# A change to a kernel

A Trainium2 kernel in raw Bass. Each change is traced through the code before it is run; then its result is given, and at the end why.

## The inputs

From the reference program:

~~~python
D_MODEL = 1024
BATCH = 1
SEQ = 256
DEPTH = 1
CTX_LEN = 256
GRID_W = 64
EPS = 1e-6
HG_HEADS = 4
HG_DK = 128
HG_DV = 128
HG_KDIM = HG_HEADS * HG_DK
HG_WIDTH = HG_HEADS * HG_DV
CHUNK = 32
HY_WIDTH = 512
HY_SHORT = 3
HY_EMB = 33
HY_FILTER_HIDDEN = 64
HY_FILTER_SCALE = 0.05
HY_DECAY_TARGET = 1e-2
HY_FAST_PCT = 0.3
HY_SLOW_PCT = 1.5
SPLIT_POINTS = (HG_KDIM, 2 * HG_KDIM, 3 * HG_KDIM, 3 * HG_KDIM + HG_WIDTH,
                3 * HG_KDIM + 2 * HG_WIDTH, 3 * HG_KDIM + 2 * HG_WIDTH + 3 * HY_WIDTH)
IN_WIDTH = 3 * HG_KDIM + 2 * HG_WIDTH + 3 * HY_WIDTH + 2 * D_MODEL
N_GROUPS = 4
EXPERTS_PER_GROUP = 8
TOP_K = 2
D_EXPERT = 512
F32 = jnp.float32
DEPTH_2 = 2
N_RET_HEADS = 4
RET_HEAD_DIM = 128
N_GLA_HEADS = 4
GLA_KEY_DIM = 64
GLA_VAL_DIM = 128
GLA_GATE_RANK = 16
GLA_GATE_NORM = 16.0
D_FF = 4 * D_MODEL
CHUNK_2 = 64
ROPE_BASE = 10000.0
LN2 = 0.6931471805599453
RET_W = N_RET_HEADS * RET_HEAD_DIM
GLA_K = N_GLA_HEADS * GLA_KEY_DIM
MIX_W = RET_W + GLA_V
def setup_inputs(seed=0):
    out = dict(first_inputs(seed))
    for name, value in second_inputs(seed + 1).items():
        if name != "x":
            out[name + "_2"] = value
    return out
def setup_inputs(seed=0):
    import zlib
    import numpy as np
    out = dict(_drawn_inputs(seed))
    spreads = {}
    factors = {'ctx': 8.0,
     'c_ctx': 8.0,
     'ada_b': 3.046,
     'norm1_g': 3.208,
     'hgrn_lb': 4.907,
     'hgrn_norm_g': 6.71,
     'hy_conv_b': 8.0,
     'hy_filt_b1': 3.816,
     'hy_filt_freq1': 5.273,
     'hy_filt_freq2': 6.138,
     'moe_router_g_b': 28.287,
     'moe_router_e_b': 24.729,
     'norm1_g_2': 4.085,
     'gla_gate_b_2': 3.722,
     'gla_norm_g_2': 8.0,
     'norm2_g_2': 4.344,
     'final_g_2': 2.712,
     'norm2_g': 2.979}
    for name, (base, spread) in spreads.items():
        noise = np.random.default_rng([zlib.crc32(name.encode()), seed]).standard_normal(out[name].shape)
        drawn = base * np.exp(spread * noise) if base else spread * noise
        out[name] = jnp.asarray(drawn.astype(out[name].dtype))
    for name, factor in factors.items():
        out[name] = (out[name] * factor).astype(out[name].dtype)
    return out
~~~

## The kernel

This version passes the check below. Parts that the changes do not touch are left out, as marked.

~~~python
from contextlib import ExitStack
import numpy as np
import concourse.bass as bass
from concourse import mybir
F32 = mybir.dt.float32
F32R = mybir.dt.float32r
BF16 = mybir.dt.bfloat16
I32 = mybir.dt.int32
ALU = mybir.AluOpType
ACT = mybir.ActivationFunctionType
AX = mybir.AxisListType
P = 128
D = 1024
KT = D // P
# ... lines 15 to 33 left out
RING = 4
MRING = 6
# ... lines 36 to 117 left out
def build(nc, T, out):
    ctx = ExitStack()
    with ctx:
        def sb(name, shape, dt=F32):
            return ctx.enter_context(nc.sbuf_tensor(name, shape, dt))
        sems = {}
        def S(name):
            if name not in sems:
                sems[name] = ctx.enter_context(nc.semaphore(name))
            return sems[name]
# ... lines 128 to 139 left out
        AR = 25600
        with ExitStack() as once:
            def shared(name, shape, dt=F32):
                return once.enter_context(nc.sbuf_tensor(name, shape, dt))
            ring = [shared(f"ring{s}", [P, KT * 512]) for s in range(RING)]
# ... lines 145 to 147 left out
        ring_r = [sb(f"ring_low{s}", [P, KT * 512], F32R) for s in range(RING)]
        Xr = sb("X_r", [P, KT, 2 * L], F32R)
        Hl = sb("H_low", [P, KT, 2 * L], F32R)
        ar_r = sb("arena_r", [P, AR], F32R)
        ps = [ctx.enter_context(nc.psum_tensor(f"bank{b}", [P, 512], F32))[:, :] for b in range(8)]
# ... lines 153 to 155 left out
        full = [ctx.enter_context(nc.semaphore(f"full{s}")) for s in range(MRING)]
        used = S("ring_used")
# ... lines 158 to 164 left out
        def AR3(off, a, b):
            return ar_r[:, off:off + a * b].rearrange("p (a b) -> p a b", a=a)
# ... lines 167 to 171 left out
        MLP0 = L0 + 18
        L1 = MLP0 + 32
        MLP1 = L1 + 18
# ... lines 175 to 184 left out
        def slot(n):
            return ring[n % RING][:, :]
        def arrived(n):
            return 16 * (n // RING + 1) - (0 if n < MOE else 16 * (NMOE // RING - NMOE // MRING))
        def low(n):
            return ring_r[n % RING][:, :]
        def as_cols(n, w=512, slot=slot):
            return slot(n)[:, 0:KT * w].rearrange("p (k n) -> p k n", k=KT)
        def as_rows(n, slot=slot):
            return slot(n).rearrange("p (k n) -> p k n", k=4)
        E5 = 8328 + 3 * 4096
        def eslot(c):
            s = c % MRING
            return ring[s][:, :] if s < RING else H[:, :, :].rearrange("p k n -> p (k n)") if s == 4 else A(E5, 4096)
        def by_blocks(row, half):
            return row.rearrange("t (k p) -> t k p", k=KT)[:, :, half * 64:(half + 1) * 64]
        def earrived(c, turns=0):
            return 16 * (c // MRING + 1 + (MOE // RING if c % MRING < RING else 0)) + turns
# ... lines 203 to 206 left out
        def _(sp):
            def load(n, src, dst, loop=None):
                if loop is not None or n >= RING:
                    sp.wait_ge(used, (0 if loop is None else loop) + (n - RING + 1))
                sp.dma_start(dst, src).then_inc(full[n % RING], 16)
            for n in range(RING):
# ... lines 213 to 220 left out
            load(MERGE, rows(T["w_proj_a"], 0, 512), as_rows(MERGE))
            load(MERGE + 1, rows(T["w_proj_b"], 0, 512), as_rows(MERGE + 1))
# ... lines 223 to 225 left out
            def expert(c, name, e, turns=None):
                if c < 4 and turns is None:
                    sp.wait_ge(used, MOE + c - RING + 1)
# ... lines 229 to 232 left out
                else:
                    sp.wait_ge(used, MOE + c - MRING + 1 + (0 if turns is None else turns))
                k = 4 if name == "moe_w_down" else KT
                sp.dma_start(eslot(c).rearrange("p (k n) -> p k n", k=k), T[name][e].rearrange("(p k) n -> p k n", p=P))\
                    .then_inc(full[c % MRING], 16)
# ... lines 238 to 255 left out
            with sp.If(more > 0):
                sp.wait_ge(used, MOE + NMOE)
                with sp.Fori(0, more) as q:
                    with sp.Fori(0, NX) as e:
                        for m, (name, view) in enumerate((("moe_w_gate", as_cols), ("moe_w_up", as_cols), ("moe_w_down", as_rows))):
# ... lines 261 to 264 left out
            for l, first, mlp in ((0, L0, MLP0), (1, L1, MLP1)):
                for j in range(7):
                    load(first + 2 * j, cols(T["w_in_2"][l], j * 512, 512), as_cols(first + 2 * j))
                load(first + 14, cols(T["w_in_2"][l], 7 * 512, 2 * RANK), as_cols(first + 14, 2 * RANK))
                for j in range(2):
                    load(first + 16 + j, cols(T["w_out_2"][l], j * 512, 512), as_cols(first + 16 + j))
                with sp.Fori(0, 4) as i:
                    n = mlp
                    per = 8 if l == 0 else 4
                    for h in range(2):
# ... lines 275 to 281 left out
                        load(n, src, as_rows(n), i * per)
# ... lines 283 to 311 left out
        W0h = [ar_r[:, 8192:12288], ar_r[:, 18432:22528]]
# ... lines 313 to 346 left out
        PICK = ar_r[:, 8072:8072 + L]
        WSL = A(7048, 1)
        YSh, YSl = ar_r[:, 10376:10376 + D], ar_r[:, 11400:11400 + D]
# ... lines 350 to 377 left out
        GQM, GQD = GT1, GLg
        GKE = [A3(0, 2, 512), A3(4096, 2, 512)]
        GKM = [A3(18848, 2, 512), A3(5120, 2, 512)]
        GKN = [A3(20896, 4, L), A3(19872, 4, L)]
        GST = [A(o, 768).rearrange("p (n t v) -> p n t v", n=3, t=2) for o in (21920, 1024)]
        GSC = [A3(22944, 16, P), A3(2048, 16, P)]
        GEND = [et[:, 32:40], et[:, 40:48]]
        GOQ = A3(4096, 4, 512)
        OUT_BANK = (6, 7, 2, 3, 0, 1, 2, 3)
        def side_of(l, h, side):
            return (2 * h + side, 2 * h + side) if l == 0 else (2 * RT_H + h, h)
        HA = A3(0, 4, 512)
        HAl = AR3(0, 4, 512)
# ... lines 391 to 396 stand in the diff
        def mlp_chunks(l, u, m, i):
            per = (4, 2)[l]
            return (MLP0, MLP1)[l] + per * u + (per - 1) * m, i * (32 if l == 0 else 16), i * 2 * per, per
        def phase_end(eng, name, wait=True):
# ... lines 401 to 406 stand in the diff
            tiles = [0]
            def mm(o, l, r, start=True, stop=True, inc=None):
                ins = nc.tensor.matmul(o, l, r, start=start, stop=stop, skip_group_check=True)
                if inc is not None:
                    ins.then_inc(S(inc), 1)
                elif pend[0]:
                    ins.then_inc(used, pend[0])
                    pend[0] = 0
                return ins
            def mm3(o, w, x, start, stop, inc=None):
                mm(o, w[0], x[0], start, False)
                mm(o, w[0], x[1], False, False)
                mm(o, w[1], x[0], False, stop, inc)
# ... lines 420 to 423 left out
            def flush():
                if pend[0]:
                    pe.drain().then_inc(used, pend[0])
                    pend[0] = 0
            def chunk_in(n, turns=0):
                pe.wait_ge(full[n % RING], arrived(n) + turns)
            def chunk_used(slots=1):
                flush()
# ... lines 432 to 474 left out
            flush()
# ... lines 476 to 484 left out
            flush()
# ... lines 486 to 488 left out
            flush()
# ... lines 490 to 492 left out
            flush()
# ... lines 494 to 496 left out
            for j, c in enumerate(WIN_ORDER[:8]):
# ... lines 498 to 502 left out
                if j < 4:
# ... lines 504 to 507 left out
                    wh, wl = W0h[j % 2].rearrange("p (k n) -> p k n", k=KT), as_cols(n, slot=low)
                else:
                    chunk_in(n)
                if j == 0:
                    o = [tile_bank() for nt in range(2)]
                    for k in range(KT):
# ... lines 514 to 516 left out
                        for nt in range(2):
                            t = slice(nt * P, (nt + 1) * P)
                            mm3(o[nt], (wh[:, k, t], wl[:, k, t]), (Hp[:, k, :], Hl[:, k, :]), k == 0, k == KT - 1,
                                "tile_done" if k == KT - 1 else None)
                    pe.wait_ge(S("filt_sin"), 2 + 2)
                for nt in range(2 if j == 0 else 0, 4):
                    o = tile_bank()
                    t = slice(nt * P, (nt + 1) * P)
                    for k in range(KT):
                        done = "tile_done" if k == KT - 1 else None
                        if c == 3:
                            mm3(o, (Hp[:, k, t], Hl[:, k, t]), (wh[:, k, :], wl[:, k, :]), k == 0, k == KT - 1, done)
                        elif j < 4:
                            mm3(o[:, 0:wide], (wh[:, k, t], wl[:, k, t]), (Hp[:, k, 0:wide], Hl[:, k, 0:wide]), k == 0, k == KT - 1, done)
# ... lines 531 to 537 left out
            flush()
            phase_end(pe, "projected")
            def gate_tile(j, nt):
# ... lines 541 to 543 left out
                for k in range(KT):
                    mm(o[:, 0:L], as_cols(n)[:, k, nt * P:(nt + 1) * P], HX[:, k, :], k == 0, k == KT - 1,
                       "tile_done" if k == KT - 1 else None)
            for b in (4, 5):
                mm(ps[b], SC[:, 0, :], SC[:, 0:4, :], True, False)
            for d in range(2):
# ... lines 550 to 573 left out
                for bi in range(2):
# ... lines 575 to 577 left out
                    for j in range(4):
                        r = slice(32 * j, 32 * j + 32)
# ... lines 580 to 597 left out
                if d == 0:
# ... lines 599 to 601 left out
                    flush()
# ... lines 603 to 639 left out
            flush()
# ... lines 641 to 649 left out
            for nt in range(KT):
# ... lines 651 to 653 left out
                for side, Y in ((0, OS), (1, YB)):
                    for k in range(4):
                        mm(o[:, side * L:(side + 1) * L], as_rows(MERGE + side)[:, k, nt * P:(nt + 1) * P], Y[:, k, :], k == 0, k == 3,
                           "merge_mm" if (side, k) == (1, 3) else None)
            pe.drain().then_inc(used, 1)
            pe.drain().then_inc(used, 1)
# ... lines 660 to 707 left out
            def rows(cu, b, turns=0):
                pe.wait_ge(full[cu % MRING], earrived(cu, turns))
                pe.wait_ge(full[(cu + 1) % MRING], earrived(cu + 1, turns))
# ... lines 711 to 715 left out
            def expert(i, u):
# ... lines 717 to 734 left out
                pe.wait_ge(full[du % MRING], earrived(du, i * 16))
                w = eslot(du).rearrange("p (k n) -> p k n", k=4)
                for nb in range(2):
                    s = slice(nb * 512, (nb + 1) * 512)
                    if nb and more2:
                        pe.wait_ge(S("hg_ready"), e + 3)
                    for k in range(FT):
                        half = slice(CAP * (k % 2), CAP * (k % 2 + 1))
                        mm(ps[6 + nb][half, :], HID[:, k, :], w[:, k, s], k < 2, k >= FT - 2, inc="down" if k == FT - 1 else None)
                chunk_used()
                for nb in range(2):
                    s = slice(nb * 512, (nb + 1) * 512)
# ... lines 747 to 759 left out
            flush()
# ... lines 761 to 765 left out
            flush()
            pe.wait_ge(S("passes_known"), 1)
            more = pe.value_load(npass[0:1, 0:1])
            with pe.If(more > 0):
                pe.drain().then_inc(S("over_begun"), 1)
                with pe.Fori(0, more) as q:
                    with pe.Fori(0, NX) as e:
# ... lines 773 to 786 left out
                        for nb in range(2):
                            for k in range(FT):
                                mm(ps[6 + nb][0:CAP, :], HID[:, k, :], as_rows(2)[:, k, nb * 512:(nb + 1) * 512], k == 0, k == FT - 1,
# ... lines 790 to 800 left out
                    tr(ps[4 + k // 2][:, (k % 2) * L + tb * P:(k % 2) * L + (tb + 1) * P], NAT[:, tb, k * P:(k + 1) * P],
                       "tokens_turned" if (k % 2, tb) == (1, 1) else None)
            for k in range(KT):
                pe.wait_ge(S("squares"), 8 * 3 + k + 1)
                mm(ps[0][:, 0:L], ones, H[:, k, 0:L], k == 0, k == KT - 1)
                if k == 0:
                    pe.wait_ge(S("pool_ready"), 10)
                mm(ps[1][:, 0:L], FIN2[:, k, :], H[:, k, 0:L], k == 0, k == KT - 1, "sum_ready" if k == KT - 1 else None)
            phase_end(pe, "experts")
            ncall = 4
            for l, first, mlp in ((0, L0, MLP0), (1, L1, MLP1)):
                W = 2 * L if l == 0 else L
                for j in range(7):
# ... lines 814 to 819 stand in the diff
                            pe.wait_ge(S("h_split"), 8 + 16 * l + k + 1)
                            for nt in range(4):
                                c = slice(nt * P, (nt + 1) * P)
                                mm3(o[nt][:, 0:W], (wh[:, k, c], wl[:, k, c]), (Hh[:, k, 0:W], Hl[:, k, 0:W]), k == 0, k == KT - 1,
                                    "tile_done" if k == KT - 1 else None)
                    elif j in (2, 5):
                        for tb in range(4):
                            o = tile_bank()
                            c = slice(tb * P, (tb + 1) * P)
                            for k in range(KT):
                                mm3(o, (Hh[:, k, c], Hl[:, k, c]), (wh[:, k, :], wl[:, k, :]), k == 0, k == KT - 1,
                                    "tile_done" if k == KT - 1 else None)
                    else:
                        for nt in range(4):
                            wide = 2 * L if j == 1 or (j == 4 and nt >= 2) else W
                            o = tile_bank()
                            c = slice(nt * P, (nt + 1) * P)
                            for k in range(KT):
                                mm3(o[:, 0:wide], (wh[:, k, c], wl[:, k, c]), (Hh[:, k, 0:wide], Hl[:, k, 0:wide]), k == 0, k == KT - 1,
                                    "tile_done" if k == KT - 1 else None)
                    chunk_used(2)
                    if j == 2:
                        flush()
# ... lines 843 to 848 left out
                n = first + 14
                chunk_in(n + 1)
                wh, wl = as_cols(n + 1, 32, slot=low), as_cols(n, 32, slot=low)
                o = tile_bank()
                for k in range(KT):
                    mm3(o[0:32, :], (wh[:, k, :], wl[:, k, :]), (Hh[:, k, :], Hl[:, k, :]), k == 0, k == KT - 1,
                        "tile_done" if k == KT - 1 else None)
                chunk_used(2)
                flush()
# ... lines 858 to 866 left out
                def variance(h, bank):
                    pe.wait_ge(S("r_sq"), 4 * l + h + 1)
                    mm(ps[bank][:, 0:W], ones, OQ[:, h, 0:W], inc="r_var")
# ... lines 870 to 911 left out
                def g_scores(d):
                    g = 2 * l + d
                    pe.wait_ge(S("gq_ready"), 2 * g + 1)
                    for ch in range(nx):
                        for h in range(4):
                            r = slice(64 * (h % 2), 64 * (h % 2) + 64)
# ... lines 918 to 922 left out
                def g_updates(d):
                    pe.wait_ge(S("gk_out"), 2 * (2 * l + d + 1))
                    for n, ch in enumerate(order[d][:3]):
                        for h in range(4):
                            r = slice(64 * (h % 2), 64 * (h % 2) + 64)
# ... lines 928 to 934 left out
                def g_inter(d):
                    for n, ch in enumerate(order[d]):
# ... lines 937 to 939 left out
                        for h in range(4):
                            r = slice(64 * (h % 2), 64 * (h % 2) + 64)
# ... lines 942 to 959 left out
                w_out = [as_cols(first + 16 + j) for j in range(2)]
                def out_tile(t, ks):
                    for k in ks:
                        mm(ps[OUT_BANK[t]][:, 0:W], w_out[t // 4][:, k, (t % 4) * P:(t % 4 + 1) * P], YT[:, k, 0:W], k == 0, k == KT - 1,
                           "w_out_mm" if k == KT - 1 else None)
                def g_sum(h):
# ... lines 966 to 968 left out
                    mm(ps[4 + h % 2][:, 0:W], ones, GOQ[:, h, 0:W], inc="g_sum")
                g_sum(0)
                g_sum(1)
                chunk_in(first + 16)
# ... lines 973 to 982 left out
                for t in range(2, KT):
                    if t == 4:
                        chunk_in(first + 17)
# ... lines 986 to 990 left out
                    for k in ((0,), (1, 2), (3,), (4,), (5,), (6,))[t - 2]:
                        stat(ncall, k, W)
                stat(ncall, KT - 1, W)
                ncall += 1
                phase_end(pe, f"l{l}_out")
                def mlp_pair(i):
                    n = mlp
                    turns = i * (32 if l == 0 else 16)
                    for u in range(2):
                        j = i * 2 + u
                        pe.wait_ge(S("w1_split"), 16 * l + 2 * j + 2)
                        opening, closing = [isinstance(i, int) and (i, u) == at for at in ((0, 0), (3, 1))]
                        def hid(nt, k):
                            c = slice(nt * P, (nt + 1) * P)
                            mm3(ps[nt][:, 0:W], (W1h_cols[:, k, c], as_cols(n, slot=low)[:, k, c]), (Hh[:, k, 0:W], Hl[:, k, 0:W]),
                                k == 0, k == KT - 1, "hid_mm" if k == KT - 1 else None)
# ... lines 1007 to 1035 stand in the diff
                            if closing and nt >= 2:
                                stat(ncall, nt - 2, W)
# ... lines 1038 to 1048 stand in the diff
                phase_end(pe, f"l{l}_mlp")
        @block.scalar
        def _(act):
            A_ = nc.scalar.activation
            own = [0]
            tiles = [0]
            done = [0]
            def link(ins):
                own[0] += 1
                ins.then_inc(S("act_own"), 1)
                act.wait_ge(S("act_own"), own[0])
            def rsqrt(o, i, n):
                link(A_(o, i, ACT.Ln, scale=1.0 / n, bias=vec("eps")))
# ... lines 1062 to 1070 left out
            def shifted(b, which, halves, to=None):
                for k in range(KT):
                    for s in halves:
                        done[0] += 1
                        act.wait_ge(S("scaled"), done[0])
                        c = slice(s * L, (s + 1) * L)
                        A_((H if to is None else to)[:, k, c], H[:, k, c], ACT.Identity, bias=mod[:, b, 24 * which + k, s:s + 1])\
                            .then_inc(S("normed"), 1)
            def tile():
                t = tiles[0]
                tiles[0] += 1
                act.wait_ge(S("tile_done"), t + 1)
                return ps[(t + 1) % 4]
            def take(o, i, f=ACT.Copy, **kw):
                A_(o, i, f, **kw).then_inc(S("tile_free"), 1)
            def ada_rows(g, bank, row, ncols=512):
                act.wait_ge(S("ada_rows"), g + 1)
                A_(mrow[row][:, 0:ncols], ps[bank][:, 0:ncols], ACT.Copy).then_inc(S("ada_rows_out"), 1)
# ... lines 1089 to 1108 left out
            for k in range(KT):
# ... lines 1110 to 1114 left out
                if k == 3:
                    for ft in range(4):
                        act.wait_ge(S("filt_mm"), 4 + ft + 1)
                        A_(KS[:, ft, :], ps[(0, 3, 5, 4)[ft]][:, :], ACT.Copy).then_inc(S("filt_sin"), 1)
# ... lines 1119 to 1167 left out
            for d in range(2):
# ... lines 1169 to 1172 left out
                for j in range(4):
                    act.wait_ge(S("turned"), 4 * d + j + 1)
                    o = (KDN, KEN)[j // 2][:, (j % 2) * 4:(j % 2) * 4 + 4, :]
                    A_(o, ps[j][:, :].rearrange("p (a b) -> p a b", a=4), ACT.Copy).then_inc(S("turned_out"), 1)
                phase_end(act, "scan_f" if d == 0 else "scan_b")
            for b in range(2):
                v = ps[4 + b][:, :].rearrange("p (a b) -> p a b", a=2)
                A_(OS[:, 2 * b:2 * b + 2, :], v, ACT.Copy)
# ... lines 1181 to 1193 left out
            for tb in range(2):
                act.wait_ge(S("tokens_turned"), tb + 1)
                A_(UN[:, tb, :], ps[4 + tb][:, :], ACT.Copy).then_inc(S("un_ready"), 1)
# ... lines 1197 to 1207 left out
            for b in range(4):
                act.wait_ge(S("tokens_turned"), 2 + b + 1)
                A_(by_blocks(HB[:, 0, b // 2, :], b % 2), ps[b][:, :].rearrange("t (p k) -> t k p", k=KT), ACT.Copy).then_inc(S("h_natural"), 1)
            for tb in range(TB):
                act.wait_ge(S("h_rest"), 2 * tb + 2)
                A_(HB[:, 1, tb, :], HN[:, tb, :], ACT.Copy).then_inc(S("h_natural"), 1)
# ... lines 1214 to 1220 left out
            def gathered_out(b, e):
                act.wait_ge(S("gathered"), e + 1)
                A_(HGs[b], ps[7][:, :].rearrange("p (a b) -> p a b", a=KT), ACT.Copy).then_inc(S("hg_ready"), 1)
            def rows_out(e):
                act.wait_ge(S("row_sums"), e + 1)
                A_(UG.rearrange("s (k p) -> s k p", k=FT), ps[4][:, :].rearrange("s (p k) -> s k p", k=FT), ACT.Copy).then_inc(S("rows_out"), 1)
            def expert(i, u):
# ... lines 1228 to 1234 left out
                for nb in range(2):
                    act.wait_ge(S("down"), 2 * e + nb + 1)
                    A_(YSh[:, nb * 512:(nb + 1) * 512], ps[6 + nb][:, :], ACT.Copy, scale=WSL).then_inc(S("ys_high"), 1)
# ... lines 1238 to 1250 left out
            with act.If(more > 0):
                with act.Fori(0, more) as q:
                    with act.Fori(0, NX) as e:
                        g = q * NX + e
                        act.wait_ge(S("over_gathered"), g + 1)
                        A_(HG, ps[4][:, :], ACT.Copy).then_inc(S("over_gather_out"), 1)
# ... lines 1257 to 1259 left out
                        A_(YS[0:CAP, 0:512], ps[6][0:CAP, :], ACT.Copy)
                        act.wait_ge(S("over_weights"), g + 1)
                        A_(YS[0:CAP, 512:1024], ps[7][0:CAP, :], ACT.Copy).then_inc(S("over_out"), 1)
            act.wait_ge(S("experts_done"), 1)
            for nb in range(2):
                for tb in range(TB):
                    A_(NAT[:, tb, nb * 512:(nb + 1) * 512], ps[2 * tb + nb][:, :], ACT.Copy).then_inc(S("h_natural"), 1)
# ... lines 1267 to 1278 left out
            for l in range(LAYERS):
                W = 2 * L if l == 0 else L
# ... lines 1281 to 1290 left out
                for j in range(8):
                    for nt in range(1 if j == 7 else 4):
                        o = tile()
                        if j == 0:
                            take(RQ[:, nt, 0:W], o[:, 0:W], scale=float(P) ** -0.5)
# ... lines 1296 to 1299 left out
                        elif j == 3:
                            take(YT[:, nt, 0:W], o[:, 0:W], ACT.Silu)
                        elif j == 4 and nt < 2:
                            take(GQ[:, nt, 0:W], o[:, 0:W], scale=float(GL_K) ** -0.5)
# ... lines 1304 to 1307 left out
                        elif j == 6:
                            take(YT[:, 4 + nt, 0:W], o[:, 0:W], ACT.Silu)
# ... lines 1310 to 1317 left out
                def keys_out(h):
                    act.wait_ge(S("rk_turned"), l * RT_H + h + 1)
                    A_(RKN[h % 2], ps[4][:, 0:2 * P].rearrange("p (a b) -> p a b", a=2), ACT.Copy).then_inc(S("rk_out"), 1)
                def state_out(h):
                    act.wait_ge(S("r_state"), l * RT_H + h + 1)
                    A_(RST[h % 2], ps[4][:, L:2 * L].rearrange("p (a b) -> p a b", a=2), ACT.Copy).then_inc(S("r_state_out"), 1)
                def head_square(h):
                    act.wait_ge(S("r_head"), l * RT_H + h + 1)
                    A_(OQ[:, h, 0:W], ps[h][:, 0:W], ACT.Square).then_inc(S("r_sq"), 1)
                def head_inverse(h, bank):
                    act.wait_ge(S("r_var"), l * RT_H + h + 1)
                    rsqrt(OQ[:, h, 0:W], ps[bank][:, 0:W], P).then_inc(S("r_inverse"), 1)
# ... lines 1330 to 1348 left out
                def gate_keys(d):
                    for b in range(2):
                        act.wait_ge(S("gk_turned"), 2 * (2 * l + d) + b + 1)
                        A_(GKN[d][:, 2 * b:2 * b + 2, :], ps[(6, 4)[d] + b][:, :].rearrange("p (a b) -> p a b", a=2), ACT.Copy)\
# ... lines 1353 to 1382 left out
                for h in range(4):
                    act.wait_ge(S("g_out"), 4 * l + h + 1)
                    A_(GOQ[:, h, 0:W], ps[h][:, 0:W], ACT.Square).then_inc(S("g_sq"), 1)
                for h in range(4):
                    act.wait_ge(S("g_sum"), 4 * l + h + 1)
                    rsqrt(GOQ[:, h, 0:W], ps[4 + h % 2][:, 0:W], P).then_inc(S("g_inverse"), 1)
                phase_end(act, f"l{l}_att")
                def high_w1(n):
                    for a in range(2):
                        s = slice(2048 * a, 2048 * (a + 1))
                        A_(W1h[:, s], slot(n)[:, s], ACT.Copy).then_inc(S("w_high"), 1)
                n = (MLP0, MLP1)[l]
                act.wait_ge(full[n % RING], arrived(n))
                high_w1(n)
                for k in range(KT):
                    act.wait_ge(S("w_out_added"), 8 * l + k + 1)
                    square(k, W).then_inc(S("squares"), 1)
                phase_end(act, f"l{l}_out")
                mean_root(4 + 2 * l, W)
                shifted(1 + l, 1, (0, 1) if l == 0 else (0,), Hh)
                def mlp_pair(i):
                    for u in range(2):
                        if not (isinstance(i, int) and u == 0):
                            n, turns, chunks, back = mlp_chunks(l, u, 0, i)
                            act.wait_ge(full[n % RING], arrived(n) + turns)
                            act.wait_ge(used, n - back + 1 + chunks)
                            high_w1(n)
                        n, turns, chunks, back = mlp_chunks(l, u, 1, i)
                        act.wait_ge(full[n % RING], arrived(n) + turns)
                        act.wait_ge(used, n - back + 1 + chunks)
                        A_(W2h, slot(n), ACT.Copy).then_inc(S("w_high"), 1)
                        for nt in range(4):
                            n = 32 * l + (i * 2 + u) * 4 + nt + 1
                            act.wait_ge(S("hid_mm"), n)
                            A_(HA[:, nt, 0:W], ps[nt][:, 0:W], ACT.Relu).then_inc(S("hid_relu"), 1)
                            act.wait_ge(S("hid_relu"), n)
                            A_(HAh[:, nt, 0:W], HA[:, nt, 0:W], ACT.Square)
                            A_(HA[:, nt, 0:W], HA[:, nt, 0:W], ACT.Square).then_inc(S("hid_square"), 1)
                        if (l, u) == (0, 1):
                            ada_rows(7 + i, 7, 0, ADA_COLS)
                mlp_pair(0)
                with act.Fori(1, 4) as i:
                    mlp_pair(i)
                tables()
# ... lines 1427 to 1432 stand in the diff
        @block.gpsimd
        def _(pool):
            G = nc.gpsimd
            def bring(dst, src, sem):
                pool.dma_start(dst, src).then_inc(S(sem), 16)
            tall = lambda a: a.rearrange("(k p) n -> p k n", p=P)
            bring(vecs[:, :], T["vecs"], "vecs_in")
            bring(base[:, :], T["base"], "base_in")
            bring(f_z[0:33, :], T["hy_z"], "filter_in")
            bring(f_w1[0:33, :], T["hy_filt_w1"], "filter_in")
            bring(f_w2[0:64, :], T["hy_filt_w2"], "filter_in")
            bring(f_w3[0:64, :], T["hy_filt_w3"], "filter_in")
# ... lines 1445 to 1448 left out
            for j in range(2):
                n = win(j)
                pool.wait_ge(full[n % RING], arrived(n))
                if j:
                    pool.wait_ge(S("filt_mm"), 8)
                for a in range(2):
                    s = slice(2048 * a, 2048 * (a + 1))
                    G.tensor_copy(W0h[j][:, s], slot(n)[:, s]).then_inc(S("pool_ready"), 1)
                    pool.wait_ge(S("pool_ready"), 4 * j + 2 * a + 1)
                    G.tensor_tensor(low(n)[:, s], slot(n)[:, s], W0h[j][:, s].bitcast(F32), ALU.subtract).then_inc(S("pool_ready"), 1)
            phase_end(pool, "filters")
            pool.wait_ge(S("tile_done"), 16)
# ... lines 1461 to 1470 left out
            for tb in range(TB):
                pool.wait_ge(S("h_natural"), 4 + tb + 1)
                i = G.tensor_tensor(HB[:, 2, tb, :], HN[:, tb, :], HB[:, 1, tb, :], ALU.subtract)
            i.then_inc(S("pool_ready"), 1)
            pool.wait_ge(S("sum_ready"), 3)
            for k in range(KT):
                i = G.tensor_scalar(FIN2[:, k, :], ones, lbc[:, k:k + 1], None, ALU.mult)
            i.then_inc(S("pool_ready"), 1)
            pool.wait_ge(full[L0 % RING], arrived(L0))
            pool.wait_ge(used, L0 + 1 - RING + 1)
            G.tensor_copy(low(L0 + 1), slot(L0)).then_inc(S("pool_ready"), 1)
            pool.wait_ge(S("pool_ready"), 11)
            G.tensor_tensor(low(L0), slot(L0), low(L0 + 1).bitcast(F32), ALU.subtract).then_inc(full[(L0 + 1) % RING], 16)
            phase_end(pool, "experts")
            bring(b2t, T["b2"], "b2_in")
            bring(gmask, T["b2_mask"].rearrange("p (a b) -> p a b", a=2), "b2_in")
# ... lines 1487 to 1493 stand in the diff
                    lf, lb_ = lgam[:, h:h + 1], lgam[:, 4 + h:5 + h]
                    c = 3 * (l * RT_H + h)
                    G.tensor_scalar(w, EF, lf, None, ALU.mult)
                    G.tensor_scalar(q, EB, lb_, None, ALU.mult).then_inc(S("r_arg"), 1)
                    pool.wait_ge(S("r_arg"), c + 1)
                    G.tensor_tensor(w, w, q, ALU.add).then_inc(S("r_arg"), 1)
                    pool.wait_ge(S("r_arg"), c + 2)
                    G.tensor_scalar(q[:, 0, :], ROWT[0], lf, None, ALU.mult)
                    G.tensor_scalar(q[:, 1, :], ROWT[1], lb_, None, ALU.mult).then_inc(S("r_arg"), 1)
                pool.wait_ge(S("lgam"), l + 1)
                pool.wait_ge(S("b2_in"), 16 * (4 + l))
                head_args(0)
# ... lines 1506 to 1511 left out
                G.memset(GSC[0], 0.0).then_inc(S("gsc_clear"), 1)
                pool.wait_ge(S("y_ready"), 8 * l + 4)
                G.memset(GSC[1], 0.0).then_inc(S("gsc_clear"), 1)
                phase_end(pool, f"l{l}_att")
                def low_w1(i, u):
                    n = mlp_chunks(l, u, 0, i)[0]
                    for a in range(2):
                        s = slice(2048 * a, 2048 * (a + 1))
                        pool.wait_ge(S("w_high"), 24 * l + (i * 2 + u) * 3 + a + 1)
                        G.tensor_tensor(low(n)[:, s], slot(n)[:, s], W1h[:, s].bitcast(F32), ALU.subtract).then_inc(S("w1_split"), 1)
                low_w1(0, 0)
                phase_end(pool, f"l{l}_out")
                def mlp_pair(i):
                    for u in range(2):
                        j = i * 2 + u
                        if not (isinstance(i, int) and u == 0):
                            low_w1(i, u)
                        for nt in range(4):
                            pool.wait_ge(S("hid_square"), 32 * l + j * 4 + nt + 1)
                            G.tensor_tensor(HAl[:, nt, 0:W], HA[:, nt, 0:W], HAh[:, nt, 0:W].bitcast(F32), ALU.subtract)\
# ... lines 1532 to 1538 left out
        def _(dve):
# ... lines 1540 to 1562 left out
            def scale(b, which, k, s, root=RS):
                c = slice(s * L, (s + 1) * L)
                V.scalar_tensor_tensor(H[:, k, c], X[:, k, c], gsc[:, b, which, k, s:s + 1], root[:, c], ALU.mult, ALU.mult)\
                    .then_inc(S("scaled"), 1)
            def low_half(b, which, k, s, high=Hh):
                c = slice(s * L, (s + 1) * L)
                lows[0] += 1
                dve.wait_ge(S("normed"), lows[0])
                return V.scalar_tensor_tensor(Hl[:, k, c], H[:, k, c], mod[:, b, 24 * which + k, s:s + 1], high[:, k, c].bitcast(F32),
                                              ALU.add, ALU.subtract)
# ... lines 1573 to 1592 left out
            V.tensor_tensor(lbc[:, 8:16], vec("lb", 0, 8), lbc[:, 0:8], ALU.subtract)
            V.tensor_tensor(lbc[:, 16:24], vec("lb", 8, 8), lbc[:, 0:8], ALU.subtract).then_inc(S("lb_arg"), 1)
            TWO_PI, ROUND = 2 * np.pi, 12582912.0
            HI = 6.28125
            for i in range(2):
# ... lines 1598 to 1604 left out
                link(V.tensor_scalar(k, k, ROUND, None, ALU.subtract))
# ... lines 1606 to 1616 left out
            def split_first(j):
                n = win(j)
                dve.wait_ge(full[n % RING], arrived(n))
                link(V.tensor_copy(W0h[j % 2], slot(n)))
                V.tensor_tensor(low(n), slot(n), W0h[j % 2].bitcast(F32), ALU.subtract).then_inc(S("w_split"), 1)
# ... lines 1622 to 1638 left out
            def scan_prep(d):
# ... lines 1640 to 1652 left out
                V.tensor_tensor(KM, KM, LC[d], ALU.subtract).then_inc(S("ctx_arg"), 1)
                v = lambda a: a.rearrange("p h (c k) -> p h c k", k=HG_C)
                mid, end = (16, 31) if d == 0 else (15, 0)
                for h in range(HG_H):
# ... lines 1657 to 1659 left out
                    V.tensor_tensor(QM[:, h, :].rearrange("p (c k) -> p c k", k=HG_C), B, m, ALU.subtract)
                    i = V.tensor_tensor(QD[:, h, :].rearrange("p (c k) -> p c k", k=HG_C), e, B, ALU.subtract)
# ... lines 1662 to 1673 left out
            for j in range(8):
                if j in (1, 2):
                    dve.wait_ge(S("tile_done"), 4 * j)
                    split_first(j + 1)
                if j == 4:
                    dve.wait_ge(S("tile_done"), 16)
# ... lines 1680 to 1715 left out
            for f in range(2):
# ... lines 1717 to 1722 left out
                V.tensor_tensor(YF[:, f, :], YF[:, f, :], UT[:, 0, :], ALU.subtract)
# ... lines 1724 to 1756 left out
            for b in range(4):
                dve.wait_ge(S("h_natural"), b + 1)
                V.tensor_tensor(by_blocks(HN[:, b // 2, :], b % 2), ps[b][:, :].rearrange("t (p k) -> t k p", k=KT),
                                by_blocks(HB[:, 0, b // 2, :], b % 2), ALU.subtract).then_inc(S("h_rest"), 1)
# ... lines 1761 to 1775 left out
            V.tensor_tensor(r3(16, 4), gl_, bc(gm, [P, TB, NG]), ALU.subtract).then_inc(S("rt_arg"), 1)
# ... lines 1777 to 1791 left out
            V.tensor_tensor(ex, m2, m1, ALU.subtract).then_inc(S("rt_arg"), 1)
# ... lines 1793 to 1834 left out
            def expert(i, u):
# ... lines 1836 to 1843 left out
                for nb in range(2):
                    s = slice(nb * 512, (nb + 1) * 512)
                    dve.wait_ge(S("ys_high"), 2 * e + nb + 1)
                    V.scalar_tensor_tensor(YSl[:, s], ps[6 + nb][:, :], WSL, YSh[:, s].bitcast(F32), ALU.mult, ALU.subtract)\
# ... lines 1848 to 1878 left out
            def split_chunk(n, c=KT * 512):
                dve.wait_ge(full[n % RING], arrived(n))
                dve.wait_ge(used, n + 1 - RING + 1)
                link(V.tensor_copy(low(n + 1)[:, 0:c], slot(n)[:, 0:c]))
                V.tensor_tensor(low(n)[:, 0:c], slot(n)[:, 0:c], low(n + 1)[:, 0:c].bitcast(F32), ALU.subtract)\
                    .then_inc(full[(n + 1) % RING], 16)
# ... lines 1885 to 1897 left out
            link(V.tensor_scalar(RS1, ps[0][:, 0:L], EPS, None, ALU.add))
            V.scalar_tensor_tensor(RS[:, 0:L], RS1, EPS, ps[1][:, 0:L], ALU.mult, ALU.add).then_inc(S("experts_added"), 1)
            dve.wait_ge(S("rms_ready"), 4)
            for k in range(KT + 1):
                if k < KT:
                    scale(1, 0, k, 0)
                if k:
                    low_half(1, 0, k - 1, 0).then_inc(S("h_split"), 1)
            dve.wait_ge(S("rms_ready"), 5)
            for k in range(KT):
                V.scalar_tensor_tensor(X[:, k, 0:L], X[:, k, 0:L], vec("fin", k), RS1, ALU.mult, ALU.mult)
            ncall = 5
            for l in range(LAYERS):
# ... lines 1911 to 1920 stand in the diff
                        dve.wait_ge(S("swapped"), 4 * l + 2 * m + a + 1)
                        i = V.tensor_tensor(ROT[:, 2 * a:2 * a + 2, :], bc(RSIN.unsqueeze(1), [P, 2, L]),
                                            ps[4 + 2 * m + a][:, :].rearrange("p (a b) -> p a b", a=2), ALU.mult)
                    link(i)
                    link(V.tensor_tensor(M[:, :, 0:L], M[:, :, 0:L], bc(RCOS.unsqueeze(1), [P, 4, L]), ALU.mult))
                    link(V.tensor_tensor(M[:, :, 0:L], M[:, :, 0:L], ROT, ALU.add))
                for j in range(5, 7):
                    split_chunk(first + 2 * j)
                split_chunk(first + 14, KT * 2 * RANK)
                dve.wait_ge(S("tile_free"), 48 + 29 * l + 12)
                heads_of = RV.rearrange("p t (h v) -> p (t h) v", h=RT_H)
                link(V.tensor_reduce(RMU, heads_of, AX.X, ALU.add))
                V.scalar_tensor_tensor(heads_of, bc(RMU.unsqueeze(2), [P, 4 * RT_H, P]), -1.0 / P, heads_of, ALU.mult, ALU.add)
# ... lines 1934 to 1958 left out
                def head_norm(h):
                    dve.wait_ge(S("r_inverse"), l * 4 + h + 1)
                    link(V.tensor_tensor(OQ[:, h, 0:W], ps[h][:, 0:W], OQ[:, h, 0:W], ALU.mult))
                    V.tensor_tensor(YT[:, h, 0:W], YT[:, h, 0:W], OQ[:, h, 0:W], ALU.mult).then_inc(S("y_ready"), 1)
                nx = 4 if l == 0 else 2
                by_chunk = lambda a: a.rearrange("p t (c k) -> p (t c) k", k=P)
                def gate_sums(d):
                    dve.wait_ge(S("g_soft"), 2 * l + d + 1)
                    link(V.scalar_tensor_tensor(GLg[d], GT1[d], 0.0, GLg[d], ALU.min, ALU.subtract))
# ... lines 1968 to 1973 left out
                def gate_args(d):
                    v = by_chunk(GLg[d])
                    mid, end = (63, 127) if d == 0 else (64, 0)
                    V.tensor_tensor(by_chunk(GT1[d]), v, bc(v[:, :, mid:mid + 1], [P, 8, P]), ALU.subtract)
                    V.tensor_tensor(by_chunk(GKE[d]), bc(v[:, :, end:end + 1], [P, 8, P]), v, ALU.subtract).then_inc(S("g_arg"), 1)
# ... lines 1979 to 1981 left out
                def gate_products(d):
# ... lines 1983 to 1985 left out
                    V.tensor_tensor(GQM[d][:, :, 0:W], GQM[d][:, :, 0:W], GQ[:, :, 0:W], ALU.mult).then_inc(S("gq_ready"), 1)
                def gate_queries(d):
                    dve.wait_ge(S("g_exp"), 3 * (2 * l + d) + 3)
                    V.tensor_tensor(GQD[d][:, :, 0:W], GQD[d][:, :, 0:W], GQ[:, :, 0:W], ALU.mult).then_inc(S("gq_ready"), 1)
# ... lines 1990 to 2038 left out
                for h in range(4):
                    dve.wait_ge(S("g_inverse"), 4 * l + h + 1)
                    link(V.tensor_tensor(GOQ[:, h, 0:W], ps[h][:, 0:W], GOQ[:, h, 0:W], ALU.mult))
                    V.scalar_tensor_tensor(YT[:, 4 + h, 0:W], GOQ[:, h, 0:W], vec("gla_g", l), YT[:, 4 + h, 0:W], ALU.mult, ALU.mult)\
                        .then_inc(S("y_ready"), 1)
                phase_end(dve, f"l{l}_att")
                def add(t, o, gate):
                    for s in range(W // L):
                        i = V.scalar_tensor_tensor(X[:, t, s * L:(s + 1) * L], o[:, s * L:(s + 1) * L], mod[:, 1 + l, gate + t, s:s + 1],
                                                   X[:, t, s * L:(s + 1) * L], ALU.mult, ALU.add)
                    return i
                for t in range(KT):
                    dve.wait_ge(S("w_out_mm"), 8 * l + t + 1)
                    add(t, ps[OUT_BANK[t]], 16).then_inc(S("w_out_added"), 1)
                for k in range(2):
                    dve.drain().then_inc(S("mlp_bank_free"), 1)
                phase_end(dve, f"l{l}_out")
                norm(ncall, 1 + l, 1, (0, 1) if l == 0 else (0,))
                ncall += 1
                def mlp_pair(i):
                    for u in range(2):
                        closing = isinstance(i, int) and (i, u) == (3, 1)
                        dve.wait_ge(S("w_high"), 24 * l + (i * 2 + u) * 3 + 3)
                        n = mlp_chunks(l, u, 1, i)[0]
# ... lines 2063 to 2074 stand in the diff
                if l == 0:
                    phase_end(dve, "l0_mlp")
            dve.wait_ge(S("rms_ready"), ncall + 1)
            for k in range(KT):
                V.scalar_tensor_tensor(X[:, k, 0:L], X[:, k, 0:L], vec("fin2", k), RS[:, 0:L], ALU.mult, ALU.mult).then_inc(S("finished"), 1)
            phase_end(dve, "l1_mlp")
_OUTS = [((1, L, D), "float32")]
def kernel(**inputs):
    import concourse.bacc as _bacc
    from concourse.bass_utils import run_bass_kernel_spmd as _run
    I = {k: np.asarray(v) for k, v in inputs.items()}
    nc = _bacc.Bacc("TRN2", target_bir_lowering=False, num_devices=1)
    arrays = dict(tables())
# ... lines 2088 to 2108 left out
    parts = {
# ... lines 2110 to 2118 left out
        "eps": np.full((P, 1), EPS, np.float32), "one": np.ones((P, 1), np.float32),
        "f1": pad(I["hy_filt_b1"], I["hy_filt_freq1"]), "f2": pad(I["hy_filt_b2"], I["hy_filt_freq2"]),
    }
    arrays["vecs"] = np.ascontiguousarray(np.concatenate([parts[name] for name, _ in VEC], axis=1))
# ... lines 2123 to 2131 left out
~~~

## The check

Each version is built for the chip and then run in the instruction-level simulator with its race detector on. The run must end, and the outputs must be finite and agree with the reference within bounds. A version can fail by a data race, a semaphore race, a deadlock, NaN or inf, wrong values, a read of memory that it has not written, or a refusal by the build. The simulator fills memory that was never written with NaN and refuses most reads of bytes that still belong to an earlier tile. The race detector takes semaphore waits and drains, with what follows from them, as order. Queue order serves between TensorE's matmuls and transposes, except in the row-tile case below; on another engine it does not order a compute instruction's write after an earlier compute instruction's read, whatever the distance. It also counts as data races, when nothing orders them, two engines on one PSUM bank and 32-partition quadrant, reads included; two matmuls from different row tiles of one tiling mode into one bank and quadrant; and two Pool instructions in which different Q7 cores both read or both write the same 16 partitions, the cores being counted from each operand's start partition. A wait on an engine's compute instruction covers its earlier compute instructions. Most reads of SBUF or PSUM bytes last written under another tensor's name are refused, padding included.

## Change 1, to the kernel above

~~~diff
--- before.py
+++ after.py
@@ -391,6 +391,8 @@
         HAh = AR3(2048, 4, 512)
         Hh = AR3(18848, KT, 512)
         W1h, W2h = ar_r[:, 4096:8192], ar_r[:, 8192:12288]
+        NEXTh = [W1h[:, 0:2048], W1h[:, 2048:4096], ar_r[:, 12288:14336], ar_r[:, 22944:24992]]
+        MLP_BANK = (4, 5, 2, 3)
         W1h_cols, W2h_rows = W1h.rearrange("p (k n) -> p k n", k=KT), W2h.rearrange("p (k n) -> p k n", k=4)
         def follow(i, u, n):
             return not isinstance(i, int) or u + n < 2
@@ -401,6 +403,12 @@
             eng.drain().then_inc(S("phase"), 1)
             if wait:
                 eng.wait_ge(S("phase"), 4 * (PHASES.index(name) + 1))
+        class NextHigh:
+            def __init__(self, j):
+                self.parts = [h.rearrange("p (k n) -> p k n", k=4) for h in NEXTh[2 * j:2 * j + 2]]
+            def __getitem__(self, at):
+                rows_, k, c = at
+                return self.parts[k // 4][rows_, k % 4, c]
         @block.tensor
         def _(pe):
             pend = [0]
@@ -814,6 +822,8 @@
                     n = first + 2 * j
                     chunk_in(n + 1)
                     wh, wl = as_cols(n + 1, slot=low), as_cols(n, slot=low)
+                    if l and j < 2:
+                        wh = NextHigh(j)
                     if j == 0:
                         o = [tile_bank() for nt in range(4)]
                         for k in range(KT):
@@ -1007,29 +1017,28 @@
                         if opening:
                             for k in range(KT):
                                 pe.wait_ge(S("h_split"), 8 + 16 * l + 8 + k + 1)
-                                for nt in range(4):
+                                for nt in range(3):
                                     hid(nt, k)
-                        else:
-                            for nt in range(4):
-                                for k in range(KT):
-                                    hid(nt, k)
+                        for nt in range(3 if opening else 0, 4):
+                            if nt >= 2 and not opening:
+                                pe.wait_ge(S("mlp_bank_free"), 66 * l + j * 8 + nt - 1)
+                            for k in range(KT):
+                                hid(nt, k)
                         chunk_used()
-                        if l == 1:
-                            flush()
                         n += 1
                         if l == 0:
                             for a in range(2):
                                 ada(n, 7 + i, 7, 2 * u + a, 4, ADA_COLS, turns)
                                 n += 1
                         pe.wait_ge(S("w_split"), 2 + 8 * l + j + 1)
-                        for nt, ks in [(0, (0, 1, 2)), (1, (0, 1, 2)), (0, (3,)), (1, (3,))] + [(t, (0, 1, 2, 3)) for t in range(2, KT)]:
+                        for nt, ks in [(t, (0, 1, 2)) for t in range(3)] + [(t, (3,)) for t in range(3)] + [(t, (0, 1, 2, 3)) for t in range(3, KT)]:
                             if ks[0] == 0:
-                                pe.wait_ge(S("mlp_bank_free"), (64 + 2) * l + j * 8 + nt + 1)
+                                pe.wait_ge(S("mlp_bank_free"), 66 * l + (j * 8 + nt - 1 if nt >= 4 or not (isinstance(i, int) and j == 0) else 2))
                             if nt == 0:
                                 pe.wait_ge(S("hid_out"), 32 * l + j * 4 + ks[-1] + 1)
                             c = slice(nt * P, (nt + 1) * P)
                             for k in ks:
-                                mm3(ps[4 + nt % 2][:, 0:W], (W2h_rows[:, k, c], as_rows(n, slot=low)[:, k, c]), (HAh[:, k, 0:W], HAl[:, k, 0:W]),
+                                mm3(ps[MLP_BANK[nt % 4]][:, 0:W], (W2h_rows[:, k, c], as_rows(n, slot=low)[:, k, c]), (HAh[:, k, 0:W], HAl[:, k, 0:W]),
                                     k == 0, k == 3, "mlp_mm" if k == 3 else None)
                             if (nt, ks[-1]) == (KT - 1, 3):
                                 chunk_used()
@@ -1038,11 +1047,11 @@
                             if (l, u, nt) == (0, 1, 3):
                                 ada_turn(7 + i, 7, 0, 4, ADA_COLS)
                         n += 1
-                    flush()
                 mlp_pair(0)
                 with pe.Fori(1, 3) as i:
                     mlp_pair(i)
                 mlp_pair(3)
+                flush()
                 for k in (KT - 2, KT - 1):
                     stat(ncall, k, W)
                 ncall += 1
@@ -1427,6 +1436,14 @@
                 for k in range(KT):
                     act.wait_ge(S("mlp_bank_free"), 66 * l + 2 + 56 + k + 1)
                     square(k, W).then_inc(S("squares"), 1)
+                    if l == 0 and 1 <= k <= 4:
+                        c, a = (k - 1) // 2, (k - 1) % 2
+                        n = L1 + 2 * c
+                        if a == 0:
+                            act.wait_ge(full[n % RING], arrived(n))
+                        if k == 1:
+                            act.wait_ge(used, MLP0 + 28 + 1)
+                        A_(NEXTh[k - 1], slot(n)[:, 2048 * a:2048 * (a + 1)], ACT.Copy).then_inc(S("next_high"), 1)
                 if l:
                     mean_root(7, L)
                 phase_end(act, f"l{l}_mlp")
@@ -1487,7 +1504,14 @@
             for l in range(LAYERS):
                 bring(GUP[0:32, :, :], T["gup"][l].rearrange("d r n -> r d n"), "b2_in")
                 if l:
+                    n = L1 + 2
+                    for a in range(2):
+                        s = slice(2048 * a, 2048 * (a + 1))
+                        pool.wait_ge(S("next_high"), 2 + a + 1)
+                        i = G.tensor_tensor(low(n)[:, s], slot(n)[:, s], NEXTh[2 + a].bitcast(F32), ALU.subtract)
+                    i.then_inc(full[(n + 1) % RING], 16)
                     phase_end(pool, "l0_mlp")
+                    pool.wait_ge(S("tile_done"), 48 + 29 + 8)
                 W = 2 * L if l == 0 else L
                 def head_args(h):
                     w, q = Wd[h % 3], RQD[h % 3]
@@ -1911,10 +1935,9 @@
                 W = 2 * L if l == 0 else L
                 first = (L0, L1)[l]
                 if l:
-                    split_chunk(first)
                     norm(ncall, 1 + l, 0, (0, 1))
                     ncall += 1
-                for j in range(1, 5):
+                for j in range(1 + l, 5):
                     split_chunk(first + 2 * j)
                 for m, M in enumerate((RQ, RK)):
                     for a in range(2):
@@ -2063,12 +2086,19 @@
                         V.tensor_tensor(low(n), slot(n), W2h.bitcast(F32), ALU.subtract).then_inc(S("w_split"), 1)
                         for t in range(KT):
                             dve.wait_ge(S("mlp_mm"), 64 * l + (i * 2 + u) * 8 + t + 1)
-                            add(t, ps[4 + t % 2], 40).then_inc(S("mlp_bank_free"), 1)
+                            add(t, ps[MLP_BANK[t % 4]], 40).then_inc(S("mlp_bank_free"), 1)
                             if (l, u, t) == (0, 1, 4):
                                 take_chunk(2, 7 + i, 7, i * 12, 4, ADA_COLS)
                                 if closing:
                                     dve.wait_ge(S("ada_out"), 2 + 11)
                                     gains(2)
+                            if l == 0 and closing and t in (4, 5):
+                                a = t - 4
+                                s = slice(2048 * a, 2048 * (a + 1))
+                                dve.wait_ge(S("next_high"), a + 1)
+                                i_ = V.tensor_tensor(low(L1)[:, s], slot(L1)[:, s], NEXTh[a].bitcast(F32), ALU.subtract)
+                                if a:
+                                    i_.then_inc(full[(L1 + 1) % RING], 16)
                 with dve.Fori(0, 3) as i:
                     mlp_pair(i)
                 mlp_pair(3)
~~~

### Trace

1. The hunks, in order.
   - a: adds `NEXTh` (four 2048-column pieces of `ar_r`: 4096, 6144, 12288, 22944) and `MLP_BANK = (4, 5, 2, 3)`.
   - b: class `NextHigh` maps a k index to one of those pieces.
   - c: PE, layer 1, j<2, takes `wh` from `NextHigh`.
   - d: PE, MLP. The opening interleaves three hid tiles, not four. Hid tiles 2 and 3 get a `mlp_bank_free` wait. The `l == 1` flush goes. The down-projection list splits three tiles, and its banks become 4, 5, 2, 3.
   - e: the per-pair flush moves behind `mlp_pair(3)`.
   - f: ACT writes `NEXTh` between squares and increments `next_high`.
   - g: Pool splits chunk L1+2, and later waits for `tile_done` 85.
   - h: DVE drops `split_chunk(first)` and the j=1 split in layer 1.
   - i: DVE adds from `MLP_BANK`, and splits chunk L1 at t=4 and t=5 of the closing pass.

2. Hunks a and b: does `NEXTh` overlap MLP data still in use? `Hh` spans 18848 to 22944, `W2h` 8192 to 12288, `HAh` 2048 to 4096. The pieces at 12288 and 22944 start exactly where `W2h` and `Hh` end. Pieces 0 and 1 are `W1h` itself; step 6 takes up their reuse. The lines naming other owners of 12288:14336 are left out. For k=5, `NextHigh` picks part 1, row block 1, which matches the columns ACT copied.

3. Hunk d, bank counts. DVE gives 2 increments of `mlp_bank_free` at the start of each layer's MLP and 8 per j, so 66 per layer.
   - Hid tile 2 of pass j reuses bank 2, last read by the add of t=6 in pass j-1: 66l + 2 + 8(j-1) + 7 = 66l + 8j + 1. The code gives `j * 8 + nt - 1` = 8j + 1.
   - Hid tile 3 needs t=7: 8j + 2, as coded.
   - Down tile t>=4 needs t-4 of the same pass: 2 + 8j + (t-3) = 8j + t - 1, as coded.
   - Down tile t<4 in pass j>=1 needs t+4 of pass j-1: also 8j + t - 1.
   - At j=0, 66l + 2 is the initial pair.

   Can down tile 2 overwrite bank 2 while ACT still reads hid tile 2? The nt=0 entry waits for `hid_out` 4j+3. Pool's subtraction for hid tile 2 waits for `hid_square`, which follows ACT's Relu of `ps[2]`. The increment itself is in left-out lines, but that threshold is also what makes HAl tile 2 readable, so bank 2 is free by then. Bank 3 follows the 4j+4 wait of `(0, (3,))`.

4. Hunks d and e, removed flushes. `pend` rides on the next matmul without its own increment. After W1 of pass j in layer 1 that is the first down matmul. After W2 it is the first hid matmul of pass j+1. Does that close a cycle? ACT's `high_w1` for pass j+1 waits for `used` covering W1 of pass j, posted in the down phase at the latest. ACT's W2 copy for j+1 waits for W2 of pass j, posted by the first hid matmul of j+1. That matmul needs only `w1_split`, which follows `high_w1`. No cycle here.

5. Hunk d, the closing pass (i=3, u=1, j=7). The unchanged lines directly after the `chunk_used()` test, at the same indentation inside `for nt, ks`, are:
   `if closing and nt >= 2:` / `stat(ncall, nt - 2, W)`.
   The old list visited nt=2 once, after `(0, (3,))` and `(1, (3,))`. The new list runs:
   - (0,(0,1,2)), (1,(0,1,2)), (2,(0,1,2)): at the third entry nt=2, so `stat(ncall, 0, W)` is issued here.
   - (0,(3,)), (1,(3,)), (2,(3,)): `stat(ncall, 0, W)` again.
   - 3 to 7: stat 1 to 5.

   Is the early call harmless? It sums the squares of row block 0 of the finished residual. Layer 0: ACT's square for k=0 waits for `mlp_bank_free` at 2 + 56 + 0 + 1 = 59. The count stands at 2 + 7·8 = 58 after pass 6. The 59th comes from DVE's add of t=0 in pass 7, which waits for `mlp_mm` at 56 + 1 = 57. `mlp_mm` is incremented only with `"mlp_mm" if k == 3 else None`, so tile 0's increment comes from `(0, (3,))`, three entries after the stat call began.

   The body of `stat` is in left-out lines. The printed sum of the same kind waits for `squares` at `8 * 3 + k + 1` before its matmul, and ACT increments `squares` after every square. If `stat` waits in that way, PE stops in its own instruction stream at `squares` for k=0, and the matmuls that would release it lie behind that stop. The chain is PE on `squares`, ACT on `mlp_bank_free` 59, DVE on `mlp_mm` 57, PE. Each engine has its own instruction stream and they meet only through semaphores, as the Trainium skill's page "Trainium Architecture — The Big Picture" says, so no engine gets past this. Without such a wait the second call's matmul would read H unordered with ACT's write, a race instead.

6. Hunk f: may ACT overwrite `W1h` while hid matmuls read it? `act.wait_ge(used, MLP0 + 28 + 1)` covers W1 of layer 0's last pass, chunk MLP0+28, and its increment sits on a later PE matmul. Pool's read of `W1h` preceded those hid matmuls through `w1_split`. Each half of L1 or L1+2 is read behind `full[n % RING]` at `arrived(n)`.

7. Hunks g and h: does the split of L1+2 still signal PE? Pool waits for `next_high` 3 and 4, writes `low(n)`, and its last subtraction adds 16 to `full[(n + 1) % RING]`, the semaphore of `chunk_in(n + 1)`. DVE does the same for L1 at a=1. Both removed splits are thus replaced once each. Pool later clears `GSC[0]`, the bytes of piece 3. `tile_done` at 48 + 29 + 8 = 85 covers the eight tiles of j=0 and j=1, so PE has finished with piece 3.

8. Hunk i: the DVE splits at t=4 and t=5 wait for `next_high` 1 and 2, produced after ACT's squares k=1 and k=2. Those need adds of t=1 and t=2, earlier in DVE's stream. No cycle of its own, but step 5 stops DVE at t=0 first.

9. Weighing. Bank counts, flush removal and split handover hold on the printed lines. Step 5 is met on every schedule, in layer 0's last MLP pass: a statistic for block 0 requested before the matmul that finishes block 0. The second call, with the same k=0, would only restart the sum. The remaining doubt is the unseen body of `stat` and the unseen owner of 12288:14336. The forecast is a deadlock.

Verdict before the run: it deadlocks (chance of passing: 4 in 100).

### Result

The version deadlocked.

~~~text
DeadlockException: Deadlock detected!
simulate(): machine quiescent with 55 timeline(s) still parked — deadlock:
  core 0 I-10629: parked on SemWait { wait: SyncWait { sync_type: semaphore, id: 220, ant_name: Some("mlp_mm"), wait_mode: sem_ge_imm, wait_value: Some(57), wait_reg: None }, receive_overhead_ns: 7 }
  core 0 I-360: parked on SemWait { wait: SyncWait { sync_type: semaphore, id: 106, ant_name: Some("ring_used"), wait_mode: sem_ge_imm, wait_value: Some(187), wait_reg: None }, receive_overhead_ns: 0 }
  core 0 I-5114: parked on SemWait { wait: SyncWait { sync_type: semaphore, id: 124, ant_name: Some("squares"), wait_mode: sem_ge_imm, wait_value: Some(41), wait_reg: None }, receive_overhead_ns: 29 }
[cut]
~~~

## Trying a fix

Step 5 found this fault. The cut message shows its three waits: `squares` at 41 is 8·5 + 0 + 1, the statistic of block 0 with `ncall` 5; `mlp_mm` at 57 is DVE's first add of pass 7; `ring_used` at 187 is likely a follower. The call must run only once tile 2 is complete.

~~~diff
--- before.py
+++ after.py
@@ -1043,5 +1043,5 @@
                             if (nt, ks[-1]) == (KT - 1, 3):
                                 chunk_used()
-                            if closing and nt >= 2:
+                            if closing and nt >= 2 and ks[-1] == 3:
                                 stat(ncall, nt - 2, W)
                             if (l, u, nt) == (0, 1, 3):
~~~

The partial entry `(2, (0, 1, 2))` no longer calls `stat`. The call for block 0 follows `(2, (3,))`, when tile 0's `mlp_mm` 57 is already posted, so DVE's add and ACT's square can run. Blocks 1 to 5 keep their places, one call each, in both layers. The remaining risk is a fault hidden behind the stop: left-out users of 12288:14336, the bank of `stat`, or the handover of the early splits. The printed counts hold. Chance of passing: 85 in 100.

The patched version passed the check.

The run confirms that the `(2, (0, 1, 2))` visit caused the stop and that no second fault shows in the simulator; the patched version was not run on a chip. It cures the fault and gives up no part of the change. "its three waits" is loose in one point: ACT's wait for 59 is not among those printed, and `ring_used` as a follower stays a guess at left-out lines. "The call must run only once tile 2 is complete" is stricter than the fault asks: the wait for block 0 needs only tile 0's last matmul, in the entry `(0, (3,))`, ahead of it. No hunk was tested alone.

## Why change 1 failed

The rule is that a wait must not stand in an engine's own stream ahead of the instruction that, through other engines, satisfies it. It follows from each engine running its own stream in order.

Before the change `nt` equal to 2 occurred once, after `(0, (3,))` and `(1, (3,))`, so tile 0 was finished before its statistic was asked for.

A chip would hang too (not run): the wait is unsatisfiable from the code's own order, and the Trainium skill's page on debugging hangs lists that as a cause.

The trace in hindsight. Step 5 decided it and reached the real cause, with 59 and 57 counted correctly.

It has one false phrase: "three entries after the stat call began". The call follows the third entry, and `(0, (3,))` is the fourth, so it is the very next one. The cycle is unchanged.

Step 5 rested on the left-out body of `stat`, guessing its wait from a printed neighbour; the parked wait on `squares` now supports that guess. Step 9's remark that the second call "would only restart the sum" also rested on that body.

Step 2 says that the lines naming other owners of 12288:14336 are left out, which is false of one: the printed `YSl`, `ar_r[:, 11400:11400 + D]`, runs to 12424 and is used by the experts. The doubt about the rest came from left-out lines; the patched version keeps `NEXTh` there and passed, so no simulator fault arises from it.

To carry over. When a loop's work list is split so that an index occurs twice, check each unchanged test on that index in the loop body: it may now fire on the first visit, before the matmul that releases what its call waits for.
